# A change to a kernel

A Trainium2 kernel in raw Bass. Each change is traced through the code before it is run; then its result is given, and at the end why.

## The inputs

From the reference program:

~~~python
D_MODEL = 2048
BATCH = 1
SEQ = 256
DEPTH = 1
CTX_LEN = 256
GRID_W = 64
N_MIXERS = 3
MIXER_NA = 0
MIXER_GMLP = 1
MIXER_CONV = 2
NA_HEADS = 16
HEAD_DIM = D_MODEL // NA_HEADS
WIN_H = 8
WIN_W = 16
QROWS = 2
GM_WIDTH = 2 * D_MODEL
GM_GROUPS = 16
GM_GROUP_DIM = GM_WIDTH // GM_GROUPS
GM_CHUNK = 128
FFN_DIM = 5504
N_MOD = 6
EPS = 1e-6
H_A = 8
DQK_A = 128
DV_A = 256
D_A = H_A * DV_A
QK_A = H_A * DQK_A
CHUNK = 64
CONV_K = 4
H_B = 16
D_NOPE = 128
D_ROPE = 64
D_HQK = D_NOPE + D_ROPE
D_VB = 128
D_B = H_B * D_VB
Q_LORA = 512
KV_LORA = 512
Q_BLOCK = 128
ROPE_THETA = 10000.0
NEG_INF = -1e30
SPLIT_SIZES = (QK_A, QK_A, D_A, D_A, H_A, H_A, D_A, Q_LORA, KV_LORA, D_ROPE, D_B, D_MODEL, D_MODEL)
N_IN = sum(SPLIT_SIZES)
_drawn_inputs = setup_inputs
def setup_inputs(seed=0):
    out = dict(first_inputs(seed))
    for name, value in second_inputs(seed + 1).items():
        if name != "x":
            out[name + "_2"] = value
    return out
def setup_inputs(seed=0):
    import zlib
    import numpy as np
    out = dict(_drawn_inputs(seed))
    spreads = {}
    factors = {'norm_mix_g': 8.0,
     'b_ada': 2.739,
     'na_q_g': 8.0,
     'na_k_g': 8.0,
     'na_rpb': 8.0,
     'ffn_conv_b': 8.0,
     'norm_g_2': 8.0,
     'mlstm_norm_g_2': 8.0,
     'q_lat_g_2': 8.0,
     'kv_lat_g_2': 8.0,
     'q_norm_g_2': 8.0,
     'k_norm_g_2': 8.0}
    for name, (base, spread) in spreads.items():
        noise = np.random.default_rng([zlib.crc32(name.encode()), seed]).standard_normal(out[name].shape)
        drawn = base * np.exp(spread * noise) if base else spread * noise
        out[name] = __import__('jax').numpy.asarray(drawn.astype(out[name].dtype))
    for name, factor in factors.items():
        out[name] = (out[name] * factor).astype(out[name].dtype)
    return out
~~~

## The kernel

This version passes the check below. Parts that the changes do not touch are left out, as marked.

~~~python
import numpy as np
import concourse.bass as bass
import concourse.mybir as mybir
F32 = mybir.dt.float32
F32R = mybir.dt.float32r
I32 = mybir.dt.int32
ALU = mybir.AluOpType
ACT = mybir.ActivationFunctionType
AX = mybir.AxisListType.X
T = 256
D = 2048
KC = 16
KB = 1024
NEG = -1.0e30
EPS = 1e-6
ADA_W = 1024
NRAW = 5
FIRST = (156, 160, 164, 168, 186, 195, 199, 203)
NCH = 8
NSPL = 3
NB = 4
TOKENS = ("v", "v2", "mv", "sig", "silu", "out", "mix", "mixb", "wa", "wb", "lat", "qr", "qn", "kn", "wo", "down0",
          "down1", "wout")
TWO_PI = 2 * np.pi
MAGIC = 12582912.0
def turn_parts():
    parts, rem = [], TWO_PI
    for bits in (5, 17):
        parts.append(float(np.round(rem * 2.0 ** bits) / 2.0 ** bits))
        rem -= parts[-1]
    return parts + [float(np.float32(rem))]
TURN = turn_parts()
SECOND = ((("sig", 0), ("sig", 1), ("sig", 2),
# ... lines 34 to 38 left out
UP_PASS = ((0, 11, 0, 22), (11, 22, 22, 21))
class Waits:
    def __init__(self, engine):
        self.engine, self.seen = engine, {}
    def wait_ge(self, sem, val):
        if val > self.seen.get(id(sem), 0):
            self.seen[id(sem)] = val
            self.engine.wait_ge(sem, val)
class Chain:
    def __init__(self, sem):
        self.sem, self.n = sem, 0
    def up(self):
        self.n += 1
        return 1
def mat_tiles(w, segs, k0=0, nk=KC):
    width = sum(s[1] for s in segs)
    step = max(1, 1024 // width)
    return [("mat", w, k, min(step, k0 + nk - k), segs) for k in range(k0, k0 + nk, step)]
def chunk_tiles(c):
    return [("chunk", "w_ada", k, 2, [(256 * c, 256), (D + 256 * c, 256)]) for k in range(0, KC, 2)]
def ada_tiles(col):
    return [("ada", "w_ada", k, 1, [(col, ADA_W)]) for k in range(KC)]
def weave(a, b):
    out, n = [], 0
    for i, t in enumerate(a):
        out.append(t)
        while n < len(b) and n * len(a) < (i + 1) * len(b):
            out.append(b[n])
            n += 1
    return out
def products():
    out = []
    def add(name, g, w, segs, k0=0, nk=KC):
        out.append((name, g, k0, nk, mat_tiles(w, segs, k0, nk)))
# ... lines 73 to 110 left out
    def __init__(self, kind, n, p=-1, k=0, m=0, c=0, opens=False, closes=False, first=False, last=False):
        self.kind, self.n, self.p, self.k, self.m, self.c = kind, n, p, k, m, c
        self.opens, self.closes, self.first, self.last = opens, closes, first, last
# ... lines 114 to 139 left out
        for at in (self.mat_at, self.ada_at, self.chunk_at):
# ... lines 141 to 144 left out
        self.landed, count, before = [], [0] * slots, [None] * slots
# ... lines 146 to 152 left out
        self.steps, self.at, m, self.tile0 = [], {}, 0, []
# ... lines 154 to 179 left out
        self.order, self.use = {}, {}
    def idle(self, name, n):
        for i in range(n):
            self.at[name, i, 0] = len(self.steps)
            self.steps.append(Step("idle", len(self.steps)))
    def early(self, c):
        for half in range(2):
            self.at["early", c, half] = len(self.steps)
            self.steps.append(Step("early", c, k=half))
    def done(self, name, g):
        p = self.of[name, g]
        return self.tile0[p] + len(self.prods[p][4])
    def put(self, where, plus, job, key, phase, uses=0):
        self.side[self.at[where] + plus].append((job, key, phase, uses))
    def count(self):
        n, u = {}, 0
        for pieces in self.side:
            for job, key, phase, uses in pieces:
                if (job, phase) not in n:
                    n[job, phase] = 0
                self.order[job, key, phase] = n[job, phase]
                n[job, phase] += 1
                if uses:
                    self.use[job, key, phase] = u
                    u += uses
def schedule():
    P = Program()
# ... lines 207 to 212 left out
        at = ("early", c - 1, 0) if 1 < c < NCH - 1 else ("chunk", 8 * c + 7, 0)
# ... lines 214 to 224 left out
    at = ("early", NCH - 1, 1)
# ... lines 226 to 229 left out
        after = ("v", 1, 0) if g == 0 else ("q", g + 1, 0) if g < 7 else ("wo", 0, 0)
# ... lines 231 to 251 left out
        for hh in range(2):
# ... lines 253 to 264 left out
    def turned(name, g, at, plus):
        P.put(at, plus, "turned", (name, g), 0, 1)
        P.put(at, plus + 1, "turned", (name, g), 1)
    def residual(name, nxt, plus, norm):
        for g in range(4):
            at, n = ((name, g + 1, 0), plus) if g < 3 else (nxt, 0 if norm else plus)
            P.put(at, n, "res", (name, g), 0)
            if norm:
                P.put(at, n, "square", (norm, g), 0)
    def normed(z, at, nxt):
        P.put(at, 0, "norm", z, 0)
        for i in range(3):
            P.put(at, 0, "scale", (z, i), 0)
        for i, n in enumerate((-1, -1, -1, -1, 0, 2, 4, 5)):
            where, plus = (at, 0) if n < 0 else (nxt, n)
            P.put(where, plus, "turned", ("x" + z, i), 0, 1)
            P.put(where, plus, "turned", ("x" + z, i), 1)
            if i < 5:
                P.put(where, plus, "scale", (z, i + 3), 0)
# ... lines 284 to 311 left out
        after = ("mqk", g + 1, 0) if g < 3 else ("sig", 0, 0)
        P.put(after, 0, "mv_out", g, 0)
        for hh in range(2):
# ... lines 315 to 318 left out
    after = {x: seq[i + 1] for i, x in enumerate(seq[:-1])}
# ... lines 320 to 357 left out
    return P
SEMS = ("energy", "energy_row", "energy_sq", "rx", "early", "ada_sel", "cond", "const", "xload", "cload", "pad", "bias0", "bias1", "convw", "pos", "stored", "silu_c", "hi", "lo", "used",
        "ada_pe", "ada_dv", "ada_row", "side", "side0", "side1", "side2", "side3", "out0", "out1",
        "dve", "act", "pool", "xtload", "gbias", "res", "xsq", "xr", "scaled0", "scaled1", "xf_hi", "xh_hi", "diag", "mod_t", "mod_hi", "mod_lo", "gain", "scales", "maxed", "exped", "weighed",
        "o_hi", "biased", "masked", "l_mask", "q_sq", "k_sq", "rq",
        "centre", "gated_f", "glu", "h_hi", "h_lo",
        "rope", "tables", "kr_raw", "kr_tok", "kr_rot", "gate_a", "gate_b", "gate_d", "lat_sq", "lat_r", "lat0_hi",
        "lat1_hi", "m_centre", "m_qk", "m_a", "m_e", "m_den", "m_sq", "m_r", "qr_sq", "q_rope",
        "qn_sq", "kn_sq", "q_tok", "k_tok", "l_max", "l_exp", "l_sum", "gated", "ha_hi", "ob_hi",
        "mv_ones", "y_part", "y", "y_hi", "xo")
def build(nc, I, out):
    P = schedule()
    plan, steps = P.plan, P.steps
    base = 16512
    def at(name, shape, dt, kb):
        return nc.alloc_sbuf_tensor_at(name, shape, dt, offset=base + int(kb * KB))
    S = {n: nc.alloc_semaphore("s_" + n) for n in SEMS}
    s_raw = [nc.alloc_semaphore(f"s_raw{i}") for i in range(NRAW + len(FIRST))]
    raw = [at(f"raw{i}", [128, 1024], F32, 4 * i) for i in range(NRAW)]
# ... lines 377 to 379 left out
    X = at("X", [128, KC, T], F32, 44)
    XT = at("XT", [128, 2, D], F32, 44)
    ada_acc = [at(f"ada_acc{i}", [128, ADA_W], F32, 60 + 4 * i) for i in range(2)]
    CSP = at("CSP", [128, KC, 32], F32, 60)
    AR = [at(f"AR{i}", [128, 512], F32, 62 + 2 * i) for i in range(2)]
    used = [68]
    def const(name, shape, dt=F32):
        n = int(np.prod(shape[1:])) * 4
        t = at(name, shape, dt, used[0])
        used[0] += ((n + 31) // 32 * 32) / KB
        assert used[0] <= 74, (name, used[0])
        return t
    ident = const("ident", [128, 128])
# ... lines 393 to 401 left out
    MOD = const("MOD", [128, 6, KC])
    MODC = const("MODC", [128, 2, KC])
    bada = const("bada", [128, 6, KC])
    CS = const("CS", [128, 2, KC])
# ... lines 406 to 423 left out
    RQ = const("RQ", [128, 2, 8])
# ... lines 425 to 431 left out
    CV = const("CV", [128, 3, 8])
    CSs = const("CSs", [128, 2, KC])
    A1 = const("A1", [128, 2, KC])
    gates = at("gates", [8, 5, T], F32, 180)
    DIAG = at("DIAG", [128, 4, 128], F32, 74)
    XHL = at("XHL", [128, 2, KC, 512], F32R, 76)
    XC = at("XC", [128, KC, T], F32, 140)
    OHL = at("OHL", [128, 2, KC, T], F32R, 140)
    QB = [at(f"QB{i}", [128, 2, T], F32, 172 + 10 * i) for i in range(2)]
    KBf = [at(f"KB{i}", [128, 2, 512], F32, 174 + 10 * i) for i in range(2)]
    VB = [at(f"VB{i}", [128, 4, T], F32, 178 + 10 * i) for i in range(2)]
    SB = [at(f"SB{i}", [128, 512], F32, 192 + 2 * i) for i in range(2)]
    BH = [at(f"BH{i}", [128, 6, 64], F32, 196 + 1.5 * i) for i in range(2)]
    PT = at("PT", [128, 4, T], F32, 199)
    SQ = [at(f"SQ{i}", [128, 512], F32, 203 + 2 * i) for i in range(2)]
    RX = at("RX", [128, 512], F32, 190)
    RV = [at(f"RV{i}", [128, 512], F32, 180 + 2 * i) for i in range(2)]
    ESQ = [at(f"ESQ{i}", [128, 512], F32, 164 + 2 * i) for i in range(4)]
    NT = [at(f"NT{i}", [128, 4, T], F32, 172 + 4 * i) for i in range(2)]
    MT = [at(f"MT{i}", [128, T], F32, 180 + i) for i in range(6)]
    padt = at("padt", [120, 2, 128], F32, 192)
    rpbt = at("rpbt", [120, 2, 31], F32, 194)
    GATE = {"wo": at("G1", [128, D], F32, 108), "down0": at("G2", [128, D], F32, 192)}
    GATE["down1"] = GATE["down0"]
    RTMP = at("RTMP", [128, 2, 512], F32, 182)
    HN = {"f": at("HNF", [128, 2, D], F32, 124), "h": at("HNH", [128, 2, D], F32, 166)}
    MTF = [at(f"MTF{i}", [128, 2, T], F32, 186 + 2 * i) for i in range(2)]
    FHL = at("FHL", [128, 2, KC, T], F32R, 76)
    HID = at("HID", [128, 2, 22, T], F32R, 108)
    fcw = at("fcw", [128, 86, 3], F32, 152)
    fcb = at("fcb", [128, 86], F32, 153.25)
    CA = [at(f"CA{i}", [128, 2, 512], F32, 154 + 4 * i) for i in range(2)]
    CE = [at(f"CE{i}", [128, 512], F32, 162 + 2 * i) for i in range(2)]
    HHL = at("HHL", [128, 2, KC, T], F32R, 76)
    LAT = at("LAT", [128, 2, 2, 4, T], F32R, 108)
    HA = at("HA", [128, 2, D], F32, 124)
    OB = at("OB", [128, 2, D], F32, 140)
    MQK = [at(f"MQK{i}", [128, 4, T], F32, 156 + 4 * i) for i in range(2)]
    MV = [at(f"MV{i}", [128, 2, 2, T + 1], F32, 164 + 5 * i) for i in range(2)]
    LQN = [at(f"LQN{i}", [128, 4, T], F32, 156 + 16 * i) for i in range(2)]
    LKN = [at(f"LKN{i}", [128, 4, T], F32, 160 + 16 * i) for i in range(2)]
    LV = [at(f"LV{i}", [128, 2, 512], F32, 164 + 16 * i) for i in range(2)]
    LQR = [at(f"LQR{i}", [128, 2, T], F32, 168 + 16 * i) for i in range(2)]
    LKR = [at(f"LKR{i}", [128, 2, T], F32, 170 + 16 * i) for i in range(2)]
    LTMP = at("LTMP", [128, 2, 512], F32, 174)
    LJUNK = at("LJUNK", [128, 2, 512], F32, 192)
    MA = at("MA", [128, 2, 128], F32, 185)
    ME = at("ME", [128, 384], F32, 186)
    MP = at("MP", [128, 384], F32, 188)
    MSQ = at("MSQ", [128, 2, T], F32, 189.5)
    LS = at("LS", [128, 3, 128], F32, 188)
    LP = at("LP", [128, 3, 128], F32, 189.5)
    QKT = at("QKT", [128, 2, 4, 128], F32, 191)
    QRT = at("QRT", [128, 2, 4, 64], F32, 195)
    QRR = at("QRR", [128, 2, 4, 64], F32, 197)
    RT = at("RT", [128, 2, 4, 64], F32, 199)
    KRH = at("KRH", [128, 2, 4, 64], F32, 201)
    RA, RB = (at(f"R{n}", [128, 2, 2, 64], F32, 203 + i) for i, n in enumerate("AB"))
    KRR, KR1, KR2, KROT = (at(f"KR{n}", [128, 2, 64], F32, 205 + i / 2) for i, n in enumerate("R12T"))
    KRF = at("KRF", [64, T], F32, 186)
    posi = at("posi", [128, 2], I32, 207)
    posf = at("posf", [128, 2], F32, 207.125)
    ang, whole, turn_ = (at(f"ang{i}", [128, 2, 32], F32, 187 + i / 2) for i in range(3))
    CSN = [at(f"CSN{i}", [128, 2, 32], F32, 188.5 + i / 2) for i in range(2)]
    QJUNK = at("QJUNK", [128, 2, 4, 64], F32, 74)
    RG = [at(f"RG{i}", [128, 2, 512], F32, 60 + 4 * i) for i in range(2)]
    VHL = at("VHL", [128, 2, KC, T], F32R, 156)
    WHL = at("WHL", [128, 2, KC, T], F32R, 76)
    GA = at("GA", [128, 2, D], F32, 108)
    GB = at("GB", [128, 2, D], F32, 124)
    PG = [nc.alloc_psum_tensor(f"PG{i}", [128, 2, 512], F32) for i in range(2)]
    PS = [nc.alloc_psum_tensor(f"PS{i}", [128, 512], F32) for i in range(NB)]
    PX = PS[3]
    pad_dram = nc.dram_tensor("pad_rpb", [16 * 15 * 128 + 256], F32)
    def bank(u):
        return PS[u % NB]
    def use(job, key, phase, more=0):
        return P.use[job, key, phase] + more
    def emptying(u):
        return S[f"side{u % NB}"]
    def free(u):
        return emptying(u), u // NB + (u % NB < 3)
    def full(u):
        return S["side"], u + 1
    def emptied(u):
        return emptying(u), u // NB + 1 + (u % NB < 3)
    def nth(job, key, phase):
        return P.order[job, key, phase] + 1
    def turn(name, g):
        return g if name == "k" and g < 2 else P.of[name, g] + 1
    def out_sem(name, g):
        if name == "q" and g < 2:
            return S[f"side{g + 1}"]
        return S[f"out{turn(name, g) % 2}"]
    def out_done(name, g):
        return out_sem(name, g), turn(name, g) // 2 + 1
    def result(name, g):
        return PG[turn(name, g) % 2]
    def q_result(g):
        return PS[g + 1][:, :] if g < 2 else result("q", g)[:, 0, :]
    def product_done(name, g):
        if name in ("q", "k") and g < 2:
            n = (("k", 0), ("k", 1), ("q", 0), ("q", 1)).index((name, g))
            return (S["early"], n + 1) if n < 3 else (S["used"], KC)
        return S["used"], P.done(name, g)
    def q_squares(g):
        return ESQ[g] if g < 2 else SQ[0]
    def k_squares(g, j):
        return ESQ[2 + j] if g == 1 else SQ[j]
    def mod_done(z, c):
        return S["mod_lo"], nth("mod", (z, c), 1)
    def gate_cols(name, g):
        return GATE[name][:, 512 * g:512 * g + 512]
    def gate_done(name, g):
        return emptied(use("ada_red", (4 if name == "wo" else 6) + g // 2, 0, g % 2))
    spreads = sorted((u, x) for x, u in P.use.items()
                     if (x[0], x[2]) == ("k_mul", 0))
    def diag_nth(job, key):
        job = {"k": "k_mul"}.get(job, job)
        return [x[:2] for _, x in spreads].index((job, key)) + 1
    def flat(a):
        return a.rearrange("p a n -> p (a n)")
    def quad(a):
        return a.rearrange("p (a c) n -> p a (c n)", a=2)
    def two(a):
        return a.rearrange("p (a n) -> p a n", a=2)
    def cols4(a, g):
        return a[:, :, 512 * g:512 * g + 512]
# ... lines 560 to 562 left out
    def rev(tile, off, dims):
        return bass.AP(tile, off + 63, dims + [[-1, 64]])
    def raw_of(i):
        t = plan[i]
        return raw[P.slot[i]][:, 0:t[3] * sum(s[1] for s in t[4])]
    def weights(step):
        t = P.prods[step.p][4][step.m - P.tile0[step.p]]
        n = sum(s[1] for s in t[4])
        m = step.m % NSPL
        return (x[m][:, step.c * n:step.c * n + n] for x in (wh, wl))
    def norm_source(z, j):
        return (XC if z == "c" else X)[:, 4 * j:4 * j + 4, :]
    def rx(z):
        return RX[:, T:2 * T] if z == "c" else RX[:, 0:T]
    def mod_to(z, c):
        o = T * (z == "c")
        return XHL[:, 0, c, o:o + T], XHL[:, 1, c, o:o + T]
    def shift(z, c):
        return (MOD if z == "x" else MODC)[:, 0, c:c + 1]
    def up_group(g):
        nb = 2 if g < 21 else 1
        return nb, [(z * nb + j, z, j, 2 * g + j + 43 * z) for z in range(2) for j in range(nb)]
    def up_view(g, blk):
        return result("up", g)[:, blk // 2, T * (blk % 2):T * (blk % 2) + T]
# ... lines 587 to 591 left out
    def sync(sp):
# ... lines 593 to 595 left out
        for i, (kind, name, k, nk, segs) in enumerate(plan):
# ... lines 597 to 608 left out
            for n0, wd in segs:
                src = I[name][128 * k:128 * (k + nk), n0:n0 + wd].rearrange("(c p) n -> p c n", p=128)
                sp.dma_start(dst[:, :, col:col + wd], src).then_inc(s_raw[P.slot[i]], 16)
                col += wd
        for g in range(4):
            for j in range(2):
                w.wait_ge(*((S["xo"], g + 1) if j == 0 else out_done("wout", g)))
                sp.dma_start(out[128 * j:128 * j + 128, 512 * g:512 * g + 512],
                             XT[:, j, 512 * g:512 * g + 512]).then_inc(S["stored"], 16)
        w.wait_ge(S["stored"], 16 * 8)
    def gpsimd(po):
        w = Waits(po)
        po.memset(CSP[:, :, :], 0.0).then_inc(S["pool"], 1)
        po.memset(ones[:, :], 1.0).then_inc(S["pool"], 1)
        for dst, src in consts:
            po.dma_start(dst[tuple(slice(None) for _ in dst.shape)], I[src]).then_inc(S["const"], 16)
        po.memset(padt[:, :, :], 0.0).then_inc(S["pool"], 1)
        w.wait_ge(S["pool"], 3)
        w.wait_ge(*const_done)
        po.tensor_copy(padt[:, :, 48:79], rpbt[:, :, :]).then_inc(S["pool"], 1)
        w.wait_ge(S["pool"], 4)
        po.dma_start(pad_dram[0:30720].rearrange("(a p n) -> p a n", a=2, n=128), padt[:, :, :]).then_inc(S["pad"], 16)
        w.wait_ge(S["pad"], 16)
        w.wait_ge(*product_done("early", 0))
        po.dma_start(XT[:, :, :], I["x"].rearrange("(j p) d -> p j d", p=128)).then_inc(S["xtload"], 16)
        for h in range(16):
            s = h % 2
            if h >= 2:
                w.wait_ge(S["biased"], 2 * (h - 1))
            for half in range(2):
                src = bass.AP(pad_dram, (h * 15 + 5 - half) * 128, [[1, 64], [128, 6], [1, 64]])
                po.dma_start(BH[s][64 * half:64 * half + 64, :, :], src).then_inc(S[f"bias{s}"], 16)
            w.wait_ge(S[f"bias{s}"], 32 * (h // 2 + 1))
            po.tensor_tensor(BH[s][:, :, :], BH[s][:, :, :], na_mask[:, :].unsqueeze(1).to_broadcast([128, 6, 64]),
                             ALU.add).then_inc(S["masked"], 1)
        w.wait_ge(*product_done("v", 7))
        po.dma_start(GATE["wo"][:, :], I["b_gate"][0:1, :].to_broadcast([128, D])).then_inc(S["gbias"], 16)
        w.wait_ge(*product_done("wo", 3))
        po.dma_start(GATE["down0"][:, :], I["b_gate"][1:2, :].to_broadcast([128, D])).then_inc(S["gbias"], 16)
        po.dma_start(posi[:, :], I["positions"]).then_inc(S["pos"], 16)
        po.dma_start(fcw[:, :, :], I["ffn_cw"]).then_inc(S["convw"], 16)
        po.dma_start(fcb[:, :], I["ffn_cb"]).then_inc(S["convw"], 16)
        for g in range(22):
            nb, _ = up_group(g)
            b, n = g % 2, T * nb
            w.wait_ge(S["gated_f"], g + 1)
            po.tensor_tensor(CE[b][:, 0:n], CE[b][:, 0:n], CA[b][:, 1, 0:n], ALU.mult).then_inc(S["glu"], 1)
        w.wait_ge(*product_done("small", 0))
        for b in range(2):
            po.memset(MV[b][:, :, :, T:T + 1], 1.0).then_inc(S["mv_ones"], 1)
        for g in range(4):
            w.wait_ge(*out_done("qr", g))
            a, b = (x[:, 0, :, :].unsqueeze(2).to_broadcast([128, 2, 4, 64]) for x in (RA, RB))
            if g:
                w.wait_ge(*full(use("qn_out", g - 1, 2, 2)))
            po.tensor_tensor(QRR[:, :, :, :], QRT[:, :, :, :], a, ALU.mult)
            po.tensor_tensor(RT[:, :, :, 0:32], QRT[:, :, :, 32:64], b[:, :, :, 0:32], ALU.mult)
            po.tensor_tensor(RT[:, :, :, 32:64], QRT[:, :, :, 0:32], b[:, :, :, 32:64],
                             ALU.mult).then_inc(S["pool"], 1)
            w.wait_ge(S["pool"], 5 + g)
            po.tensor_tensor(QRR[:, :, :, :], QRR[:, :, :, :], RT[:, :, :, :], ALU.add).then_inc(S["q_rope"], 1)
    def tensor(pe):
        w = Waits(pe)
# ... lines 672 to 771 left out
        def spread(u, n):
            w.wait_ge(*free(u))
            pe.matmul(bank(u)[:, 0:128 * n], ones[:, :], flat(DIAG[:, 0:n, :]), start=True, stop=True).then_inc(S["side"], 1)
        def piece(job, key, phase):
# ... lines 776 to 863 left out
            elif (job, phase) == ("small", 3):
                w.wait_ge(S["gate_d"], 1)
                w.wait_ge(*free(u))
                for n, (row, c) in enumerate(((0, 0), (0, 128), (4, 0), (4, 128))):
                    end = pe.transpose(ps[:, 8 * n:8 * n + 8], gates[:, row, c:c + 128], ident[0:8, 0:8])
                end.then_inc(S["side"], 1)
            elif job == "mlstm":
                h, g = key, key // 2
                hh, b = h % 2, g % 2
                if phase == 0:
                    w.wait_ge(*emptied(use("small", 0, 3)))
                    w.wait_ge(S["gate_d"], 1)
                    w.wait_ge(*free(u))
                    pe.matmul(ps[:, 0:T], ident[0:8, h:h + 1].to_broadcast([8, 128]), gates[:, 3, :], start=True,
                              stop=True).then_inc(S["side"], 1)
                    q, k = MQK[b][:, hh, :], MQK[b][:, 2 + hh, :]
                    w.wait_ge(S["m_qk"], g + 1)
                    w.wait_ge(*free(u + 1))
                    pe.matmul(bank(u + 1)[:, 0:256], k[:, 0:128], q, start=True, stop=False, skip_group_check=True)
                    pe.matmul(bank(u + 1)[:, 256:384], k[:, 128:256], q[:, 128:256], start=False, stop=True,
                              skip_group_check=True).then_inc(S["side"], 1)
                elif phase == 4:
                    w.wait_ge(*emptied(use("mlstm", h, 0, 1)))
                    w.wait_ge(*out_done("mv", g))
                    w.wait_ge(S["mv_ones"], 2)
                    w.wait_ge(*free(u))
                    pe.matmul(ps[:, 0:T + 1], MP[:, 0:128], MV[b][:, 0, hh, :], start=True,
# ... lines 891 to 916 left out
            elif (job, phase) in (("qn_out", 2), ("kn_out", 2)):
                k_side = job == "kn_out"
                w.wait_ge(S["k_tok" if k_side else "q_tok"], key + 1)
                rope = KRH if k_side else QRR
                for i in range(2):
# ... lines 922 to 932 left out
                                           rope[:, n, 2 * i:2 * i + 2, :].rearrange("p a c -> p (a c)"), ident[:, :])
                end.then_inc(S["side"], 1)
            elif job == "mla":
                h, g = key, key // 4
                hh, b = h % 4, g % 2
                if phase == 0:
                    w.wait_ge(*emptied(use("qn_out", g, 2, 2)))
                    w.wait_ge(*emptied(use("kn_out", g, 2, 2)))
                    w.wait_ge(*free(u))
                    p0 = 64 * (hh % 2)
                    qn, kn = LQN[b][:, hh, :], LKN[b][:, hh, :]
                    qr, kr = LQR[b][p0:p0 + 64, hh // 2, :], LKR[b][p0:p0 + 64, hh // 2, :]
                    pe.matmul(ps[:, 0:256], qn[:, 128:256], kn, start=True, stop=False, skip_group_check=True)
                    pe.matmul(ps[:, 0:256], qr[:, 128:256], kr, start=False, stop=False, skip_group_check=True)
                    pe.matmul(ps[:, 256:384], qn[:, 0:128], kn[:, 0:128], start=False, stop=False, skip_group_check=True)
                    pe.matmul(ps[:, 256:384], qr[:, 0:128], kr[:, 0:128], start=False, stop=True,
                              skip_group_check=True).then_inc(S["side"], 1)
                elif phase == 5:
                    w.wait_ge(S["l_exp"], h + 1)
                    w.wait_ge(*free(u))
                    for n, blk in enumerate((2, 0, 1)):
# ... lines 954 to 973 left out
    def scalar(ac):
# ... lines 975 to 977 left out
        def split_upto(m):
            while front[0] < len(P.mat_at) and front[0] <= m:
                n = front[0]
                i = P.mat_at[n]
                src = raw_of(i)
                w.wait_ge(s_raw[P.slot[i]], P.landed[i])
                if n >= NSPL:
                    w.wait_ge(S["used"], n - NSPL + 1)
                ac.activation(wh[n % NSPL][:, 0:src.shape[1]], src, ACT.Copy).then_inc(S["hi"], 1)
                front[0] += 1
        def piece(job, key, phase):
# ... lines 989 to 991 left out
            elif (job, phase) == ("energy", 0):
# ... lines 993 to 996 left out
                w.wait_ge(S["xload" if z == "x" else "cload"], 16)
                ac.activation(NT[n % 2][:, :, :], norm_source(z, j), ACT.Square).then_inc(S["energy_sq"], 1)
            elif (job, phase) == ("rx", 0):
                w.wait_ge(S["energy"], 8)
                ac.activation(AR[1][:, :], PS[0][:, :], ACT.Copy).then_inc(S["energy_row"], 1)
            elif (job, phase) == ("rows", 0):
                w.wait_ge(S["ada_pe"], 8 * key + 8)
                if key >= 1:
                    w.wait_ge(S["ada_sel"], max(key - 1, 1))
                ac.activation(AR[key % 2][:, :], PX[:, :], ACT.Copy).then_inc(S["ada_row"], 1)
            elif job == "square":
                z, g = key
# ... lines 1009 to 1110 left out
            elif (job, phase) == ("small", 2):
# ... lines 1112 to 1123 left out
                w.wait_ge(S["gate_b"], 2)
                ac.activation(gates[:, 4, :], gates[:, 4, :], ACT.Exp, scale=-1.0).then_inc(S["gate_a"], 1)
            elif (job, phase) == ("lat", 0):
                w.wait_ge(*product_done("lat", key))
# ... lines 1128 to 1141 left out
            elif (job, phase) == ("m_conv", 0):
                g, b = key, key % 2
                w.wait_ge(*product_done("mqk", g))
                if g >= 2:
                    w.wait_ge(*full(use("mlstm", 2 * g - 3, 0, 1)))
                for j in range(4):
                    ch = 8 * (j // 2) + 2 * g + j % 2
# ... lines 1149 to 1154 left out
            elif (job, phase) == ("mv_out", 0):
                w.wait_ge(*product_done("mv", key))
                if key >= 2:
                    w.wait_ge(*full(use("mlstm", 2 * key - 3, 4, 1)))
                ac.activation(MV[key % 2][:, :, :, 0:T], result("mv", key)[:, :, :].rearrange("p j (h e) -> p j h e", h=2),
                              ACT.Copy).then_inc(out_sem("mv", key), 1)
            elif (job, phase) == ("mlstm", 2):
                h, u = key, use("mlstm", key, 0)
                w.wait_ge(S["m_a"], h + 1)
                if h >= 1:
                    w.wait_ge(*emptied(use("mlstm", h - 1, 0, 1)))
                w.wait_ge(*emptied(use("small", 0, 3)))
                ac.activation(ME[:, 0:128], MA[:, 0, :], ACT.Exp, bias=aT[:, 0, h:h + 1])
                ac.activation(ME[:, 128:256], bank(u)[:, 128:256], ACT.Exp,
                              bias=aT[:, 0, h:h + 1]).then_inc(emptying(u), 1)
                ac.activation(ME[:, 256:384], MA[:, 1, :], ACT.Exp, bias=aT[:, 1, h:h + 1]).then_inc(S["m_e"], 1)
            elif (job, phase) == ("mlstm", 5):
# ... lines 1172 to 1176 left out
            elif (job, phase) == ("mlstm", 7):
                h, u = key, use("mlstm", key, 4)
                w.wait_ge(S["m_r"], h + 1)
                for n in range(2):
                    c0 = 2 * (h % 2) + n
                    ac.activation(HA[:, n, T * h:T * h + T], bank(u + n)[:, 0:T], ACT.Copy,
                                  scale=mr[:, c0:c0 + 1]).then_inc(emptying(u + n), 1)
            elif (job, phase) == ("gate", 0):
                name, g = key
# ... lines 1186 to 1198 left out
            elif (job, phase) == ("qr_out", 0):
                g = key
                w.wait_ge(*product_done("qr", g))
                if g:
                    w.wait_ge(S["q_tok"], g)
                w.wait_ge(*emptied(use("mlstm", 7, 4, 1)))
                src = result("qr", g)[:, 0, :].rearrange("p (a c n) -> p a c n", a=2, c=4)
                for n in range(2):
                    for j in range(4):
                        end = ac.activation(QJUNK[:, n, j, :], src[:, n, j, :], ACT.Square,
                                            accum_out=qss[:, 1, 4 * n + j:4 * n + j + 1])
                end.then_inc(S["qr_sq"], 1)
                ac.activation(QRT[:, :, :, :], src, ACT.Copy).then_inc(out_sem("qr", g), 1)
            elif (job, phase) in (("qn_out", 0), ("kn_out", 0)):
                g, k_side = key, job == "kn_out"
                name = "kn" if k_side else "qn"
                w.wait_ge(*product_done(name, g))
                if k_side:
                    w.wait_ge(*full(use("qn_out", g, 2, 1)))
# ... lines 1218 to 1225 left out
            elif (job, phase) in (("qn_out", 3), ("kn_out", 3)):
                g, b, k_side = key, key % 2, job == "kn_out"
                u = use(job, g, 2)
                if g >= 2:
                    w.wait_ge(*full(use("mla", 4 * g - 5, 0)))
                for i in range(2):
                    w.wait_ge(*full(u + i))
                    ac.activation((LKN if k_side else LQN)[b][:, 2 * i:2 * i + 2, :], two(bank(u + i)[:, :]), ACT.Copy,
                                  scale=gn[:, int(k_side):int(k_side) + 1]).then_inc(emptying(u + i), 1)
                w.wait_ge(*full(u + 2))
                ac.activation((LKR if k_side else LQR)[b][:, :, :], two(bank(u + 2)[:, :]),
                              ACT.Copy).then_inc(emptying(u + 2), 1)
            elif (job, phase) == ("v2_out", 0):
                g, b = key, key % 2
                w.wait_ge(*product_done("v2", g))
                if g >= 2:
                    w.wait_ge(*full(use("mla", 4 * g - 5, 7)))
                ac.activation(LV[b][:, :, :], result("v2", g)[:, :, :], ACT.Copy).then_inc(out_sem("v2", g), 1)
            elif job == "mla":
                h, g = key, key // 4
                hh, b = h % 4, g % 2
                LSf = flat(LS[:, :, :])
                if phase == 1:
                    u = use("mla", h, 0)
                    w.wait_ge(S["l_mask"], h + 1)
                    ac.activation(LS[:, 0, :], bank(u)[:, 0:128], ACT.Copy).then_inc(emptying(u), 1)
                elif phase == 3:
                    w.wait_ge(S["l_max"], h + 1)
# ... lines 1254 to 1256 left out
                elif phase == 6:
                    u = use("mla", h, 5)
                    w.wait_ge(*full(u))
                    if h >= 1:
                        w.wait_ge(*full(use("mla", h - 1, 7)))
                    ac.activation(flat(LP[:, :, :]), bank(u)[:, 0:384], ACT.Copy).then_inc(emptying(u), 1)
                elif phase == 8:
                    u = use("mla", h, 7)
                    w.wait_ge(*full(u))
                    w.wait_ge(S["l_sum"], h + 1)
                    for n in range(2):
                        c0 = 2 * (h % 2) + 1 - n
                        end = ac.activation(OB[:, n, 128 * h:128 * h + 128], bank(u)[:, 128 * n:128 * n + 128], ACT.Copy,
                                            scale=lsum[:, c0:c0 + 1])
                    end.then_inc(emptying(u), 1)
            elif (job, phase) == ("turned", 1):
                (name, i), u = key, use("turned", key, 0)
# ... lines 1274 to 1306 left out
    def vector(dv):
# ... lines 1308 to 1327 left out
        def split_upto(m):
            while front[0] < len(plan) and (plan[front[0]][0] != "mat" or P.index[front[0]] <= m):
                i = front[0]
                n = P.index[i]
                if plan[i][0] == "ada":
                    ada(n)
                elif plan[i][0] == "mat":
                    src = raw_of(i)
                    x = src.shape[1]
                    w.wait_ge(S["hi"], n + 1)
                    dv.tensor_tensor(wl[n % NSPL][:, 0:x], src, wh[n % NSPL][:, 0:x], ALU.subtract).then_inc(S["lo"], 1)
                front[0] += 1
        def rsqrt(src, n, eps, sem=None, mean=1):
# ... lines 1341 to 1367 left out
        def diag(job, key, cols, n):
            d = written[0]
            assert diag_nth(job, key) == d + 1, (job, key)
            if d:
                w.wait_ge(*full(spreads[d - 1][0]))
            w.wait_ge(*const_done)
            dv.tensor_tensor(DIAG[:, 0:n, :], ident[:, :].unsqueeze(1).to_broadcast([128, n, 128]),
                             cols.unsqueeze(2).to_broadcast([128, n, 128]), ALU.mult).then_inc(S["diag"], 1)
            written[0] += 1
        def piece(job, key, phase):
# ... lines 1378 to 1550 left out
            elif (job, phase) == ("rope", 0):
# ... lines 1552 to 1566 left out
                if key == 0:
                    w.wait_ge(S["pos"], 16)
                    dv.tensor_copy(posf[:, :], posi[:, :]).then_inc(c.sem, c.up())
                    w.wait_ge(c.sem, c.n)
                    for n in range(2):
# ... lines 1572 to 1579 left out
                w.wait_ge(c.sem, c.n)
                dv.tensor_scalar(whole_, t_, MAGIC, None, ALU.add).then_inc(c.sem, c.up())
                w.wait_ge(c.sem, c.n)
                dv.tensor_scalar(whole_, whole_, -MAGIC, None, ALU.add).then_inc(c.sem, c.up())
                src = ang_
                for part in TURN:
# ... lines 1586 to 1591 left out
                w.wait_ge(c.sem, c.n)
                dv.tensor_scalar(t_, t_, -3.1415925, None, ALU.max).then_inc(S["rope"], 1)
            elif (job, phase) == ("small", 0):
                ps = result("small", 0)
# ... lines 1596 to 1599 left out
            elif (job, phase) == ("small", 2):
# ... lines 1601 to 1603 left out
                dv.tensor_tensor(KR2[:, :, 0:32], KRR[:, :, 32:64], RB[:, 1, :, 0:32], ALU.mult)
                dv.tensor_tensor(KR2[:, :, 32:64], KRR[:, :, 0:32], RB[:, 1, :, 32:64], ALU.mult).then_inc(c.sem, c.up())
                w.wait_ge(c.sem, c.n)
                dv.tensor_tensor(KROT[:, :, :], KROT[:, :, :], KR2[:, :, :], ALU.add).then_inc(S["kr_rot"], 1)
                G = gates
                w.wait_ge(S["gate_a"], 1)
                dv.tensor_scalar(G[:, 2, :], G[:, 2, :], 1.0, None, ALU.add).then_inc(S["gate_b"], 1)
                dv.memset(G[:, 4, :], 1.0)
                w.wait_ge(S["gate_a"], 2)
# ... lines 1613 to 1617 left out
                w.wait_ge(c.sem, c.n)
                dv.tensor_tensor(G[:, 0, :], G[:, 0, :], G[:, 2, :], ALU.subtract).then_inc(c.sem, c.up())
                w.wait_ge(c.sem, c.n)
                dv.tensor_tensor_scan(G[:, 3, :], G[:, 4, :], G[:, 0, :], 0.0, ALU.mult,
                                      ALU.max).then_inc(c.sem, c.up())
                w.wait_ge(c.sem, c.n)
                dv.tensor_tensor(G[:, 4, :], G[:, 2, :], G[:, 3, :], ALU.add).then_inc(S["gate_b"], 1)
                w.wait_ge(S["gate_b"], 2)
                w.wait_ge(S["gate_a"], 3)
                dv.tensor_scalar(G[:, 3, :], G[:, 3, :], -1.0, None, ALU.mult).then_inc(S["gate_d"], 1)
            elif (job, phase) == ("small", 4):
                u = use("small", 0, 3)
                w.wait_ge(*full(u))
                dv.tensor_copy(flat(aT[:, :, :]), bank(u)[:, 0:16])
                dv.tensor_copy(flat(eT[:, :, :]), bank(u)[:, 16:32]).then_inc(emptying(u), 1)
            elif (job, phase) == ("lat", 1):
                w.wait_ge(S["lat_sq"], key + 1)
                y = rsqrt(lss[:, 2 * key:2 * key + 2], 2, EPS, mean=512)
                dv.tensor_copy(lr[:, 2 * key:2 * key + 2], y).then_inc(S["lat_r"], 1)
# ... lines 1637 to 1650 left out
            elif job == "mlstm":
# ... lines 1652 to 1660 left out
                elif phase == 3:
# ... lines 1662 to 1664 left out
                    if h >= 1:
                        w.wait_ge(*full(use("mlstm", h - 1, 4, 1)))
                    dv.scalar_tensor_tensor(out=MP[:, :], in0=bank(u)[:, 0:384], scalar=128.0 ** -0.5, in1=ME[:, :],
                                            op0=ALU.mult, op1=ALU.mult).then_inc(emptying(u), 1)
                elif phase == 5:
                    u = use("mlstm", h, 4)
# ... lines 1671 to 1675 left out
                elif phase == 6:
# ... lines 1677 to 1690 left out
                    if h >= 2:
                        w.wait_ge(*emptied(use("mlstm", h - 2, 4, 1)))
                    c0 = 2 * (h % 2)
                    dv.tensor_copy(mr[:, c0:c0 + 2], y).then_inc(S["m_r"], 1)
            elif (job, phase) == ("gate", 1):
# ... lines 1696 to 1701 left out
                elif name == "sig":
                    w.wait_ge(*emptied(use("mlstm", 2 * g + 1, 4, 1)))
                else:
                    w.wait_ge(S["gated"], P.order["gate", ("sig", g), 1] + 1)
# ... lines 1706 to 1825 left out
def constants():
    c = {"ident": np.eye(128)}
    c["means"] = np.tile(1.0 / np.array([2048, 512, 256, 192, 128, 192, 192]), (128, 1))
# ... lines 1829 to 1840 left out
    c["freq"] = np.tile(f, (128, 1))
    return {n: np.ascontiguousarray(v, np.float32) for n, v in c.items()}
def kernel(**inputs):
# ... lines 1844 to 1846 left out
    def cols(v, n):
        return v.reshape(n, 128).T
    arr = {
# ... lines 1850 to 1862 left out
        "g_rope": np.tile(np.stack([a["q_norm_g_2"][0, 128:], a["k_norm_g_2"][0, 128:]]), (128, 1, 1)),
# ... lines 1864 to 1872 left out
    for name, v in arr.items():
        v = np.ascontiguousarray(v)
        arrays[f"in_{name}"] = v
        aps[name] = nc.dram_tensor(f"in_{name}", v.shape, mybir.dt.from_np(v.dtype), kind="ExternalInput").ap()
    out = nc.dram_tensor("out_x", [T, D], F32, kind="ExternalOutput").ap()
# ... lines 1878 to 1881 left out
~~~

## The check

Each version is built for the chip and then run in the instruction-level simulator with its race detector on. The run must end, and the outputs must be finite and agree with the reference within bounds. A version can fail by a data race, a semaphore race, a deadlock, NaN or inf, wrong values, a read of memory that it has not written, or a refusal by the build. The simulator fills memory that was never written with NaN and refuses most reads of bytes that still belong to an earlier tile.

## Change 1, to the kernel above

~~~diff
--- before.py
+++ after.py
@@ -364,7 +364,7 @@
         "rope", "tables", "kr_raw", "kr_tok", "kr_rot", "gate_a", "gate_b", "gate_d", "lat_sq", "lat_r", "lat0_hi",
         "lat1_hi", "m_centre", "m_qk", "m_a", "m_e", "m_den", "m_sq", "m_r", "qr_sq", "q_rope",
         "qn_sq", "kn_sq", "q_tok", "k_tok", "l_max", "l_exp", "l_sum", "gated", "ha_hi", "ob_hi",
-        "mv_ones", "y_part", "y", "y_hi", "xo")
+        "mv_ones", "grow", "zeros", "y_part", "y", "y_hi", "xo")
 def build(nc, I, out):
     P = schedule()
     plan, steps = P.plan, P.steps
@@ -471,7 +471,7 @@
     LQN = [at(f"LQN{i}", [128, 4, T], F32, 156 + 16 * i) for i in range(2)]
     LKN = [at(f"LKN{i}", [128, 4, T], F32, 160 + 16 * i) for i in range(2)]
     LV = [at(f"LV{i}", [128, 2, 512], F32, 164 + 16 * i) for i in range(2)]
-    LQR = [at(f"LQR{i}", [128, 2, T], F32, 168 + 16 * i) for i in range(2)]
+    LQR = [[at(f"LQR{i}{n}", [128, 2, T], F32, kb) for n, kb in enumerate(kbs)] for i, kbs in enumerate(((168, 74), (184, 205)))]
     LKR = [at(f"LKR{i}", [128, 2, T], F32, 170 + 16 * i) for i in range(2)]
     LTMP = at("LTMP", [128, 2, 512], F32, 174)
     LJUNK = at("LJUNK", [128, 2, 512], F32, 192)
@@ -487,13 +487,13 @@
     RT = at("RT", [128, 2, 4, 64], F32, 199)
     KRH = at("KRH", [128, 2, 4, 64], F32, 201)
     RA, RB = (at(f"R{n}", [128, 2, 2, 64], F32, 203 + i) for i, n in enumerate("AB"))
-    KRR, KR1, KR2, KROT = (at(f"KR{n}", [128, 2, 64], F32, 205 + i / 2) for i, n in enumerate("R12T"))
+    KRR, KR1, KR2, KROT = (at(f"KR{n}", [128, 2, 64], F32, kb) for n, kb in zip("R12T", (205, 205.5, 206, 207)))
     KRF = at("KRF", [64, T], F32, 186)
-    posi = at("posi", [128, 2], I32, 207)
-    posf = at("posf", [128, 2], F32, 207.125)
+    posi = at("posi", [128, 2], I32, 207.5)
+    posf = at("posf", [128, 2], F32, 207.625)
     ang, whole, turn_ = (at(f"ang{i}", [128, 2, 32], F32, 187 + i / 2) for i in range(3))
     CSN = [at(f"CSN{i}", [128, 2, 32], F32, 188.5 + i / 2) for i in range(2)]
-    QJUNK = at("QJUNK", [128, 2, 4, 64], F32, 74)
+    GROW = at("GROW", [128, T], F32, 196)
     RG = [at(f"RG{i}", [128, 2, 512], F32, 60 + 4 * i) for i in range(2)]
     VHL = at("VHL", [128, 2, KC, T], F32R, 156)
     WHL = at("WHL", [128, 2, KC, T], F32R, 76)
@@ -656,6 +656,14 @@
         w.wait_ge(*product_done("small", 0))
         for b in range(2):
             po.memset(MV[b][:, :, :, T:T + 1], 1.0).then_inc(S["mv_ones"], 1)
+        po.memset(GROW[:, :], 0.0).then_inc(S["grow"], 1)
+        w.wait_ge(*emptied(use("mlstm", 7, 4, 1)))
+        w.wait_ge(S["kr_rot"], 1)
+        for b in range(2):
+            for n in range(2):
+                p0 = 64 - 64 * n
+                po.memset(LQR[b][n][p0:p0 + 64, :, :], 0.0).then_inc(S["zeros"], 1)
+                w.wait_ge(S["zeros"], 2 * b + n + 1)
         for g in range(4):
             w.wait_ge(*out_done("qr", g))
             a, b = (x[:, 0, :, :].unsqueeze(2).to_broadcast([128, 2, 4, 64]) for x in (RA, RB))
@@ -874,7 +882,7 @@
                     w.wait_ge(*emptied(use("small", 0, 3)))
                     w.wait_ge(S["gate_d"], 1)
                     w.wait_ge(*free(u))
-                    pe.matmul(ps[:, 0:T], ident[0:8, h:h + 1].to_broadcast([8, 128]), gates[:, 3, :], start=True,
+                    pe.matmul(ps[:, 0:T], ident[:, h:h + 1].to_broadcast([128, 128]), GROW[:, :], start=True,
                               stop=True).then_inc(S["side"], 1)
                     q, k = MQK[b][:, hh, :], MQK[b][:, 2 + hh, :]
                     w.wait_ge(S["m_qk"], g + 1)
@@ -939,9 +947,9 @@
                     w.wait_ge(*emptied(use("qn_out", g, 2, 2)))
                     w.wait_ge(*emptied(use("kn_out", g, 2, 2)))
                     w.wait_ge(*free(u))
-                    p0 = 64 * (hh % 2)
+                    w.wait_ge(S["zeros"], 4)
                     qn, kn = LQN[b][:, hh, :], LKN[b][:, hh, :]
-                    qr, kr = LQR[b][p0:p0 + 64, hh // 2, :], LKR[b][p0:p0 + 64, hh // 2, :]
+                    qr, kr = LQR[b][hh % 2][:, hh // 2, :], LKR[b][:, hh // 2, :]
                     pe.matmul(ps[:, 0:256], qn[:, 128:256], kn, start=True, stop=False, skip_group_check=True)
                     pe.matmul(ps[:, 0:256], qr[:, 128:256], kr, start=False, stop=False, skip_group_check=True)
                     pe.matmul(ps[:, 256:384], qn[:, 0:128], kn[:, 0:128], start=False, stop=False, skip_group_check=True)
@@ -1205,7 +1213,7 @@
                 src = result("qr", g)[:, 0, :].rearrange("p (a c n) -> p a c n", a=2, c=4)
                 for n in range(2):
                     for j in range(4):
-                        end = ac.activation(QJUNK[:, n, j, :], src[:, n, j, :], ACT.Square,
+                        end = ac.activation(RT[:, n, j, :], src[:, n, j, :], ACT.Square,
                                             accum_out=qss[:, 1, 4 * n + j:4 * n + j + 1])
                 end.then_inc(S["qr_sq"], 1)
                 ac.activation(QRT[:, :, :, :], src, ACT.Copy).then_inc(out_sem("qr", g), 1)
@@ -1233,8 +1241,14 @@
                     ac.activation((LKN if k_side else LQN)[b][:, 2 * i:2 * i + 2, :], two(bank(u + i)[:, :]), ACT.Copy,
                                   scale=gn[:, int(k_side):int(k_side) + 1]).then_inc(emptying(u + i), 1)
                 w.wait_ge(*full(u + 2))
-                ac.activation((LKR if k_side else LQR)[b][:, :, :], two(bank(u + 2)[:, :]),
-                              ACT.Copy).then_inc(emptying(u + 2), 1)
+                if k_side:
+                    ac.activation(LKR[b][:, :, :], two(bank(u + 2)[:, :]), ACT.Copy).then_inc(emptying(u + 2), 1)
+                else:
+                    w.wait_ge(S["kr_rot"], 1)
+                    for n in range(2):
+                        rows = slice(64 * n, 64 * n + 64)
+                        end = ac.activation(LQR[b][n][rows, :, :], two(bank(u + 2)[rows, :]), ACT.Copy)
+                    end.then_inc(emptying(u + 2), 1)
             elif (job, phase) == ("v2_out", 0):
                 g, b = key, key % 2
                 w.wait_ge(*product_done("v2", g))
@@ -1624,7 +1638,8 @@
                 dv.tensor_tensor(G[:, 4, :], G[:, 2, :], G[:, 3, :], ALU.add).then_inc(S["gate_b"], 1)
                 w.wait_ge(S["gate_b"], 2)
                 w.wait_ge(S["gate_a"], 3)
-                dv.tensor_scalar(G[:, 3, :], G[:, 3, :], -1.0, None, ALU.mult).then_inc(S["gate_d"], 1)
+                w.wait_ge(S["grow"], 1)
+                dv.tensor_scalar(GROW[0:8, :], G[:, 3, :], -1.0, None, ALU.mult).then_inc(S["gate_d"], 1)
             elif (job, phase) == ("small", 4):
                 u = use("small", 0, 3)
                 w.wait_ge(*full(u))
~~~

### Trace

1. Hunks in order.
- SEMS gains "grow" and "zeros".
- LQR becomes a 2x2 list: LQR[0] at 168 and 74, LQR[1] at 184 and 205 (KiB after base), 2 KiB each.
- KROT moves 206.5 to 207, posi to 207.5, posf to 207.625. QJUNK (74) goes. GROW [128, 256] appears at 196.
- gpsimd gains a GROW memset, two waits and four half-tile memsets of LQR, with a wait on zeros after each.
- PE: the mlstm phase 0 broadcast uses `ident[:, h:h+1]` and GROW with 128 rows. mla phase 0 waits zeros >= 4 and uses full 128-row qr and kr.
- ACT: the qr_out squares go to RT. qn_out phase 3 writes LQR in two row halves after a kr_rot wait.
- DVE: the negated row goes to GROW[0:8] after grow >= 1.

2. Space. The base is 16512 bytes. posf starts at 207.625*1024 = 212608, so at 229120 absolute, and its 8 bytes end at 229128. The Trainium skill's SBUF page gives 224 KiB active per partition, 229376 bytes, so it fits. The KR tiles are 2*64*4 = 512 bytes each: 205, 205.5, 206 (ending 206.5) and 207 (ending 207.5). posi at 207.5 ends 8 bytes later, below 207.625. LQR[1][1] covers 205 to 207, so it overlaps KRR, KR1 and KR2 but not KROT.

3. GROW, who writes before the read? `po.memset(GROW[:, :], 0.0).then_inc(S["grow"], 1)` writes 128 rows. DVE runs `w.wait_ge(S["grow"], 1)` and then writes rows 0 to 7 with gate_d. PE waits gate_d 1 before the matmul. The chain is Pool, DVE, PE, each with a semaphore, so no row is unwritten.

4. Does the matmul give the same value? The stationary operand is column h of the identity, repeated over 128 columns. out[m, n] = sum over k of ident[k, h]*GROW[k, n] = GROW[h, n]. For h = 0, 3 and 7 that is row h, holding -gates row 3; rows 8 to 127 are zero. The printed readers of gates after gate_d are the transposes of rows 0 and 4, so row 3 staying positive affects neither.

5. GROW's bytes 196 to 197. Overlaps by printed name: BH[0] (196 to 197.5), G2 (192 to 200) and QRT (195 to 197). LJUNK, 192 plus 4 KiB, stops at 196. BH belongs to the first attention. G2 serves the down residuals; the memset follows `product_done("small", 0)`, and that product needs the norm over all residual columns, hence all gate reads. QRT is written by qr_out after `emptied(use("mlstm", 7, 4, 1))`. That emptying follows PE's phase 4 of head 7, which waits for the emptying of that head's phase 0 bank u+1; u+1 was filled by matmuls issued after the GROW matmul, and the PE page states that matmuls complete in program order. The overwrite is ordered.

6. Can the new wait on grow deadlock? Pool reaches the memset after small's product and the mv_ones memsets, with no wait between. DVE's gate_d work is needed by mlstm, and Pool waits on mlstm only after grow has been signalled. The later wait on mlstm 7 precedes the qr loop, whose `out_done("qr", 0)` already depends on the same emptying through ACT. kr_rot comes from DVE in small phase 2, which needs nothing from Pool's later code. No cycle forms.

7. The LQR memsets. b=0,n=0: rows 64..127 of 168; b=0,n=1: rows 0..63 of 74; b=1,n=0: rows 64..127 of 184; b=1,n=1: rows 0..63 of 205. Zeros runs 1, 2, 3, 4 with a wait after each, and PE waits 4. ACT writes rows 64n to 64n+63 of LQR[b][n], so the halves are complementary and every row read by PE has a writer. The memset cannot erase ACT's data, whichever comes first.

8. Earlier owners of those bytes. 168 to 170 meets MV[0]'s tail (164 + 4112 bytes passes 168 by 16) and MV[1] at 169. Head 7 of mlstm is emptied before the memsets, so PE has finished with both MV tiles. 184 to 186 meets MA at 185, read by ACT in phase 2, which precedes phase 7 of head 7 on ACT's queue; gates at 180 to 185 lies on partitions 0 to 7 only, and that memset touches 64 to 127. 74 to 76 is DIAG, whose printed spreads are k_mul in the first attention, and formerly QJUNK, now gone. Nothing live is overwritten.

9. 205 to 207 against KRR, KR1, KR2. KR2 is last read by `dv.tensor_tensor(KROT, KROT, KR2, ADD).then_inc(S["kr_rot"], 1)`, and KRR is read just before it. Both Pool and ACT wait kr_rot 1. Lines 1601 to 1603 and parts of ACT's small phase 2 are left out. ACT's small work precedes mlstm 7 phase 7 in its FIFO, and that emptying gates Pool; ACT's own write to LQR[1][1] follows its kr_rot wait. The product that later reads the rotated key has KROT, outside the overlap.

10. mla phase 0 numerically. For hh = 0: LQR[b][0], column block 0, live rows 0 to 63, zeros below. For hh = 3: LQR[b][1], block 1, live rows 64 to 127. LKR[b][:, hh // 2, :] holds two heads' rotary rows; `LKR[b][:, :, :]` is written on all 128 rows from the bank, so zero times a finite number adds nothing. Shapes are [128, 128] by [128, 256] and [128, 128], all starting at partition 0. The sum equals the old 64-row product.

11. Reuse and release of LQR. At g = 2, ACT waits `full(use("mla", 4 * g - 5, 0))`, head 3 phase 0, the last reader of LQR[0]. At g = 3 it is head 7, the last reader of LQR[1]. The zero halves persist, since no printed writer touches them in that span. The increment sits on the second half-copy; ACT is FIFO, and one increment per emptying keeps the side counts as they were. PE's wait on that bank covers both halves.

12. RT as junk: can ACT's squares of g meet Pool's use of RT for g-1? ACT waits `q_tok >= g`. PE reads QRR after q_tok, so q_tok must follow Pool's add into QRR, the last reader of RT, signalled by q_rope. The line that increments q_tok is left out; QRT's existing overwrite leans on the same wait. In the other direction Pool waits `out_done("qr", g)`, incremented by the QRT copy issued after the squares on ACT's FIFO. Pool then rewrites both halves 0:32 and 32:64 before the add reads RT. At g = 0 Pool has not used RT. G2's overlap at 199 to 200 is finished by then, as in step 5.

13. Operand legality. ACT reads a PSUM half at partition 64 and writes SBUF at 64. Pool memsets touch SBUF only, from partitions 0 or 64. DVE reads gates and writes GROW, both from partition 0. Pool's pool semaphore, waited at 5 + g, is untouched since the new memsets use grow and zeros.

14. Weighing. No certain fault was met: buffers, counts and products agree. The riskiest access is ACT's squares into RT, closed by `w.wait_ge(S["q_tok"], g)` on one side and `out_done("qr", g)` on the other; next is LQR[1][1] over the KR tiles, closed by the kr_rot waits. What remains open is only left-out users of the moved tiles. The forecast is a pass.

Verdict before the run: it passes the check (chance of passing: 85 in 100).

### Result

The version passed the check. It also gave the right result on a Trainium2 chip.

## Why change 1 passed

A near version failed with a data race:

~~~text
RaceCondition: Serialization hazard (Pool instruction with Q7 core 0 writing SBUF partitions 64-79 then Pool instruction with Q7 core 4 writing SBUF partitions 64-79): the earlier instruction is Pool instruction #111 and engine Pool is only synchronized with Pool instructions through #108 when the current instruction issues; two Q7 cores both reading, or both writing, the same 16 SBUF partitions at the same time can corrupt data and hang the Pool engine (seen on trn2 hardware). Make the Pool engine wait for the earlier instruction's completion before it issues the current one.
Earlier instruction:
[cut]
~~~

From that version to this one:

~~~diff
--- before.py
+++ after.py
@@ -664,4 +664,5 @@
                 p0 = 64 - 64 * n
                 po.memset(LQR[b][n][p0:p0 + 64, :, :], 0.0).then_inc(S["zeros"], 1)
+                w.wait_ge(S["zeros"], 2 * b + n + 1)
         for g in range(4):
             w.wait_ge(*out_done("qr", g))
~~~

The easiest place to break is the four Pool memsets of `LQR`. Their start `p0 = 64 - 64 * n` alternates between 64 and 0. By the message, Q7 cores are counted from an operand's start partition, so a memset at 64 has core 0 writing partitions 64-79. A 128-partition instruction starting at 0 has core 4 writing them.

The next Pool compute after the memsets is the qr loop's `po.tensor_tensor(QRR[:, :, :, :], ...)`, full height from 0. The line that orders it is `w.wait_ge(S["zeros"], 2 * b + n + 1)`: its last trip waits for 4, so all four memsets have completed. The near version lacks only this line, and then `out_done("qr", 0)`, an ACT signal, says nothing about zeros.

The message names core 0 then core 4 on 64-79, Pool #111 earlier, with Pool synchronized only through #108. No other Pool compute in the printed `gpsimd` body starts at partition 64, so #111 is an `LQR` memset with n = 0, and the current instruction is a full-height one of the qr loop, the first being the `QRR` multiply. The message is cut and names no tile; if the numbers skip waits, #108 is the `GROW` memset and #111 the `LQR[1][0]` memset. The two tiles do not overlap in bytes: the deciding rule, from the message, concerns 16-partition groups, not addresses. The Trainium skill's GPSIMD page adds that consecutive Pool instructions are no barrier between cores.

The trace in hindsight. The forecast was right, but the decisive hazard was not analysed. Step 7 recorded "Zeros runs 1, 2, 3, 4 with a wait after each" and used it only for the contents of the halves. Step 13 passed the memsets as "from partitions 0 or 64" without asking which core serves 64-79 in the next instruction. Step 14 is incomplete: it ranks "ACT's squares into RT" as the riskiest access and says that "only left-out users of the moved tiles" remain open, but the near version fails between a Pool memset and the next full-height Pool instruction, in printed lines that the zeros wait guards. The recomputed numbers hold: 229128 bytes, `MV` 4112 bytes, waits at heads 3 and 7. Steps 5, 9 and 12 rested partly on left-out lines (residual reads, small phase 2, the q_tok increment); the run reported no race there, and the chip's result was right.

To carry over. When Pool instructions on partial partitions start at a different partition from a neighbouring Pool instruction, map cores from each start and check that a completion wait separates any two that put different cores on the same 16 partitions, even where their bytes are disjoint.
